# A change to a kernel

A Trainium2 kernel in Tile for eight cores. Each change is traced through the code before it is run; then its result is given, and at the end why.

## The reference

~~~python
import jax, jax.numpy as jnp
from jax import lax
import numpy as np
D_MODEL = 1024
BATCH = 1
SEQ = 512
DEPTH = 1
N_ATTN_HEADS = 8
HEAD_DIM = 64
ATTN_WIDTH = N_ATTN_HEADS * HEAD_DIM
POOL_WIDTH = D_MODEL - ATTN_WIDTH
POOL_WINDOWS = (2, 4, 8, 16)
N_POOL_GROUPS = len(POOL_WINDOWS)
POOL_GROUP = POOL_WIDTH // N_POOL_GROUPS
IN_WIDTH = 3 * ATTN_WIDTH + POOL_WIDTH
MOBA_BLOCK = 256
MOBA_TOPK = 3
QUERY_CHUNK = 32
D_FF = 4 * D_MODEL
EPS = 1e-6
kernel_name = "hymba_moba_pool_sqrelu_block"
def _alibi_slopes(n_heads):
    return jnp.asarray(2.0 ** (-8.0 * np.arange(1, n_heads + 1) / n_heads), dtype=jnp.float32)
def rms_norm(x, g):
    xf = x.astype(jnp.float32)
    y = xf * lax.rsqrt(jnp.mean(xf * xf, axis=-1, keepdims=True) + EPS)
    return (y * g.astype(jnp.float32)).astype(x.dtype)
def moba_attention(q, k, v):
    B, H, S, Dh = q.shape
    nb = -(-S // MOBA_BLOCK)
    pad = nb * MOBA_BLOCK - S
    kp = jnp.pad(k, ((0, 0), (0, 0), (0, pad), (0, 0)))
    vp = jnp.pad(v, ((0, 0), (0, 0), (0, pad), (0, 0)))
    kb = kp.reshape(B, H, nb, MOBA_BLOCK, Dh)
    vb = vp.reshape(B, H, nb, MOBA_BLOCK, Dh)
    slopes = _alibi_slopes(H)
    scale = HEAD_DIM ** -0.5
    counts = jnp.asarray(np.clip(S - np.arange(nb) * MOBA_BLOCK, 1, MOBA_BLOCK), dtype=jnp.float32)
    kmean = kb.astype(jnp.float32).sum(axis=3) / counts[:, None]
    pos = jnp.arange(S)
    qblk = pos // MOBA_BLOCK
    gate = jnp.einsum('bhtd,bhnd->bhtn', q.astype(jnp.float32), kmean)
    past = jnp.arange(nb)[None, :] < qblk[:, None]
    gate = jnp.where(past[None, None], gate, -jnp.inf)
    n_sel = max(1, min(MOBA_TOPK, nb - 1))
    _, sel = lax.top_k(gate, n_sel)
    sel_valid = jnp.arange(n_sel)[None, :] < qblk[:, None]
    nc = S // QUERY_CHUNK
    qc = q.reshape(B, H, nc, QUERY_CHUNK, Dh).transpose(2, 0, 1, 3, 4)
    selc = sel.reshape(B, H, nc, QUERY_CHUNK, n_sel).transpose(2, 0, 1, 3, 4)
    validc = sel_valid.reshape(nc, QUERY_CHUNK, n_sel)
    bi = jnp.arange(B)[:, None, None, None]
    hi = jnp.arange(H)[None, :, None, None]
    blk_off = jnp.arange(MOBA_BLOCK)
    def chunk(args):
        c, q_c, sel_c, valid_c = args
        t = c * QUERY_CHUNK + jnp.arange(QUERY_CHUNK)
        own = t[0] // MOBA_BLOCK
        k_own = lax.dynamic_index_in_dim(kb, own, axis=2, keepdims=False)
        v_own = lax.dynamic_index_in_dim(vb, own, axis=2, keepdims=False)
        s_own = own * MOBA_BLOCK + blk_off
        sc_own = jnp.einsum('bhtd,bhsd->bhts', q_c, k_own).astype(jnp.float32) * scale
        dist_own = (t[:, None] - s_own[None, :]).astype(jnp.float32)
        sc_own = sc_own - slopes[:, None, None] * dist_own[None]
        sc_own = jnp.where((s_own[None, :] <= t[:, None])[None, None], sc_own, -jnp.inf)
        k_sel = kb[bi, hi, sel_c]
        v_sel = vb[bi, hi, sel_c]
        s_sel = sel_c[..., None] * MOBA_BLOCK + blk_off
        sc_sel = jnp.einsum('bhtd,bhtrsd->bhtrs', q_c, k_sel).astype(jnp.float32) * scale
        dist_sel = (t[None, None, :, None, None] - s_sel).astype(jnp.float32)
        sc_sel = sc_sel - slopes[None, :, None, None, None] * dist_sel
        sc_sel = jnp.where(valid_c[None, None, :, :, None], sc_sel, -jnp.inf)
        scores = jnp.concatenate(
            [sc_own, sc_sel.reshape(B, H, QUERY_CHUNK, n_sel * MOBA_BLOCK)], axis=-1)
        p = jax.nn.softmax(scores, axis=-1)
        p_own = p[..., :MOBA_BLOCK].astype(v.dtype)
        p_sel = p[..., MOBA_BLOCK:].reshape(B, H, QUERY_CHUNK, n_sel, MOBA_BLOCK).astype(v.dtype)
        out = (jnp.einsum('bhts,bhsd->bhtd', p_own, v_own)
               + jnp.einsum('bhtrs,bhtrsd->bhtd', p_sel, v_sel))
        return out.astype(q.dtype)
    out = lax.map(chunk, (jnp.arange(nc), qc, selc, validc))
    return out.transpose(1, 2, 0, 3, 4).reshape(B, H, S, Dh)
def multiscale_pool(u, w_pool, pool_scale):
    B, S, _ = u.shape
    ug = u.astype(jnp.float32).reshape(B, S, N_POOL_GROUPS, POOL_GROUP)
    cs = jnp.cumsum(ug, axis=1)
    pos = jnp.arange(S)
    outs = []
    for g, w in enumerate(POOL_WINDOWS):
        c = cs[:, :, g]
        prev = jnp.pad(c, ((0, 0), (w, 0), (0, 0)))[:, :S]
        cnt = jnp.minimum(pos + 1, w).astype(jnp.float32)[None, :, None]
        outs.append((c - prev) / cnt - ug[:, :, g])
    mixed = jnp.stack(outs, axis=2)
    y = jnp.einsum('bsgc,gcd->bsgd', mixed, w_pool.astype(jnp.float32))
    y = y.reshape(B, S, POOL_WIDTH) * pool_scale.astype(jnp.float32)
    return y.astype(u.dtype)
def setup_float32(seed: int = 0) -> dict:
    key = jax.random.key(0)
    ks = jax.random.split(key, 12)
    f32 = jnp.float32
    x = jax.random.normal(ks[0], (BATCH, SEQ, D_MODEL), f32)
    norm_mix = 1.0 + 0.02 * jax.random.normal(ks[1], (DEPTH, D_MODEL), f32)
    w_in = jax.random.normal(ks[2], (DEPTH, D_MODEL, IN_WIDTH), f32) * D_MODEL ** -0.5
    w_pool = jax.random.normal(ks[3], (DEPTH, N_POOL_GROUPS, POOL_GROUP, POOL_GROUP), f32) * POOL_GROUP ** -0.5
    pool_scale = 1.0 + 0.02 * jax.random.normal(ks[4], (DEPTH, POOL_WIDTH), f32)
    w_out = jax.random.normal(ks[5], (DEPTH, D_MODEL, D_MODEL), f32) * D_MODEL ** -0.5
    norm_mlp = 1.0 + 0.02 * jax.random.normal(ks[6], (DEPTH, D_MODEL), f32)
    w_up = jax.random.normal(ks[7], (DEPTH, D_MODEL, D_FF), f32) * D_MODEL ** -0.5
    w_down = jax.random.normal(ks[8], (DEPTH, D_FF, D_MODEL), f32) * D_FF ** -0.5
    norm_final = 1.0 + 0.02 * jax.random.normal(ks[9], (D_MODEL,), f32)
    return {"x": x, "norm_mix": norm_mix, "w_in": w_in, "w_pool": w_pool,
            "pool_scale": pool_scale, "w_out": w_out, "norm_mlp": norm_mlp,
            "w_up": w_up, "w_down": w_down, "norm_final": norm_final}
def reference_float32(x, norm_mix, w_in, w_pool, pool_scale, w_out, norm_mlp, w_up, w_down, norm_final):
    B, S, _ = x.shape
    for l in range(DEPTH):
        h = rms_norm(x, norm_mix[l])
        proj = h @ w_in[l]
        q, k, v, u = jnp.split(proj, [ATTN_WIDTH, 2 * ATTN_WIDTH, 3 * ATTN_WIDTH], axis=-1)
        to_heads = lambda t: t.reshape(B, S, N_ATTN_HEADS, HEAD_DIM).transpose(0, 2, 1, 3)
        a = moba_attention(to_heads(q), to_heads(k), to_heads(v))
        a = a.transpose(0, 2, 1, 3).reshape(B, S, ATTN_WIDTH)
        p = multiscale_pool(u, w_pool[l], pool_scale[l])
        x = x + jnp.concatenate([a, p], axis=-1) @ w_out[l]
        h = rms_norm(x, norm_mlp[l])
        x = x + jnp.square(jax.nn.relu(h @ w_up[l])) @ w_down[l]
    return rms_norm(x, norm_final)
_drawn_inputs = setup_float32
def setup_float32(seed=0):
    import zlib
    import numpy as np
    out = dict(_drawn_inputs(seed))
    spreads = {}
    factors = {'norm_mix': 4.136, 'pool_scale': 13.818, 'norm_mlp': 10.974, 'norm_final': 8.157}
    for name, (base, spread) in spreads.items():
        noise = np.random.default_rng([zlib.crc32(name.encode()), seed]).standard_normal(out[name].shape)
        drawn = base * np.exp(spread * noise) if base else spread * noise
        out[name] = __import__('jax').numpy.asarray(drawn.astype(out[name].dtype))
    for name, factor in factors.items():
        out[name] = (out[name] * factor).astype(out[name].dtype)
    return out
def setup_inputs():
    return {k: jnp.asarray(v).astype(jnp.bfloat16) for k, v in setup_float32(0).items()}
def reference(**inputs):
    out = reference_float32(**{k: v.astype(jnp.float32) for k, v in inputs.items()})
    return jax.tree.map(lambda v: v.astype(jnp.bfloat16), out)
~~~

## The kernel

This version passes the check below.

~~~python
import numpy as np
import ml_dtypes
import concourse.bass as bass
import concourse.tile as tile
from concourse import mybir
from concourse.libnrt import Fabric, PhysicalAddress
from concourse.replica_groups import logical_to_physical_core_id
BF = mybir.dt.bfloat16
F32 = mybir.dt.float32
ALU = mybir.AluOpType
ACT = mybir.ActivationFunctionType
AX = mybir.AxisListType
GROUPS = [list(range(8))]
NEG = -1e30
EPS = 1e-6
def input_shard_spec():
    eight = ("core_a", "core_b", "hbm")
    return {
        "w_out": (None, None, eight),
        "w_up": (None, None, eight),
        "w_down": (None, eight, None),
    }
def _consts():
    i = np.arange(128)
    z = np.zeros((128, 240))
    z[i, 112 + i % 16] = 1.0
    q = (i[:, None] % 16 == i[None, :] % 16).astype(np.float64)
    rest = np.concatenate([z, q], axis=1)
    return rest.astype(ml_dtypes.bfloat16)
def _per_core():
    i = np.arange(128)
    pool = np.zeros((8, 128, 272))
    aug = np.zeros((8, 2, 512))
    k = np.arange(512)
    for c in range(8):
        w = (2, 4, 8, 16)[c // 2]
        s, t = i[:, None], i[None, :]
        inside = (s <= t) & (s > t - w)
        eye = (s == t).astype(np.float64)
        pool[c, :, 0:128] = inside / np.minimum(t + 1, w) - eye
        pool[c, :, 128:256] = inside / w - eye
        t16 = i[None, :16]
        pool[c, :, 256:272] = ((s - 128) > t16 - w) / w
        slope = 2.0 ** -(c + 1)
        aug[c, 0] = slope * (k % 256)
        aug[c, 1] = slope * (k // 256 * 256)
    return pool.astype(ml_dtypes.bfloat16), aug.astype(ml_dtypes.bfloat16)
ORDER = """
tr:0.P.0 sq.A.0 gmix_t:1.P ht:2.P gmix_c.V xT.V.0 G.A rs.G.0 pj:3.P.0 sq.A.1 tr:4.P.1 pc.V.0 tr:5.P.2 sq.A.2
xT.V.1 rs.G.1 tq:6.P.0 xT.V.2 pj:7.P.1 ke.A.0 gate.G.0 rs.G.2 qe.V.0 pk:1.P.0 pc.A.1 s:0.P.0 sq.A.3 gate.G.1
tq:2.P.1 tr:3.P.3 pd.V.0 mx.V.0 ke.V.1 pm:4.P.0 pj:5.P.2 qe.V.1 xT.V.3 ex.A.0 rs.G.3 fp:6.P me.A.0 pc.A.2
g2t:7.P nm.V.0 s:1.P.1 fc.A pj:2.P.3 g2c.V mx.V.1 wof.V ex.A.1 tp:0.P.0 tq:4.P.2 pk:3.P.1 qfc.V pc.A.3 pe.V.0
ke.V.2 nm.V.1 pv:5.P.0 ff:7.P.0 pd.A.1 ce.V.0 tq:6.P.3 ff:1.P.1 qe.V.2 we.A.0 ags.G.0 ke.V.3 tp:0.P.1 pm:2.P.1
qe.V.3 s:3.P.2 pe.V.1 we.A.1 s:5.P.3 me.V.1 mx.V.2 pv:4.P.1 pk:6.P.2 ce.A.1 mx.V.3 ex.A.2 ags.G.1 pd.V.2
wo:7.P.0 ex.A.3 nm.V.2 pm:0.P.3 pm:2.P.2 hs.A.0 me.V.3 tp:1.P.2 sl.A.0 nm.V.3 wo:4.P.1 ahs.G.0 gate.G.2 pe.V.2
tp:3.P.3 me.V.2 pv:6.P.2 x2.V.0 pe.V.3 wk:5.P.0 ce.V.2 hs.A.1 up:0.P.0 kc.A.0 ags.G.2 ahs.G.1 x2.V.1 gate.G.3
aks.G.0 wk:1.P.1 pv:2.P.3 re.A.0 kc.V.1 wo:7.P.2 aks.G.1 ce.V.3 ags.G.3 z.V.0 up:3.P.1 hs.A.2 os.V.0 ahs.G.2
x2.V.2 os.V.1 wk:6.P.2 oq:5.P.0 re.A.1 dn:4.P.0.0 kc.V.2 or.V.0 aks.G.2 z.V.1 dn:1.P.0.1 os.V.2 ye.V.0.0
rrs.G.0.0 dn:0.P.1.0 ye.A.0.1 rrs.G.0.1 dn:2.P.1.1 ye.V.1.0 rd.V.0 rrs.G.1.0 wo:7.P.3 ye.A.1.1 up:6.P.2 hs.A.3
rrs.G.1.1 yv.V.0 ahs.G.3 x2.V.3 yg.V.0 fs.V.0 gos.G.0 rd.V.1 grs.G.0 wk:3.P.3 up:5.P.3 re.A.2 rt.V.0 yv.V.1
fa.A.0 kc.V.3 fs.V.1 aks.G.3 fw.V.0 yg.V.1 grs.G.1 sc.V.0.0 sc.A.0.1 gos.G.1 z.V.2 rt.V.1 os.A.3 dn:4.P.2.1
fa.A.1 re.A.3 fw.V.1 st.D.0.0 sc.V.1.1 sc.A.1.0 st.D.0.1 z.V.3 dn:1.P.2.0 ye.V.2.1 rrs.G.2.1 dn:0.P.3.0
st.D.1.1 ye.A.2.0 rrs.G.2.0 st.D.1.0 dn:2.P.3.1 ye.A.3.0 dn:7.P.3.2 ye.A.3.1 dn:6.P.3.3 rrs.G.3.0 ye.A.3.2
oq:3.P.1 rrs.G.3.1 fi:5.P.2.0 ye.A.3.3 rrs.G.3.2 or.V.1 fi.P.2.1 rrs.G.3.3 fi:4.P.3.0 yv.V.2 fi.P.3.1 fs.V.2
fi.P.3.2 fi.P.3.3 yg.V.2 grs.G.2 yv.V.3 gos.G.2 fs.V.3 yg.V.3 grs.G.3 rt.V.2 gos.G.3 fa.A.2 fw.V.2 rt.V.3
sc.V.2.0 fa.A.3 sc.V.2.1 fw.V.3 sc.V.3.0 sc.V.3.1 st.D.2.0 st.D.2.1 st.D.3.0 st.D.3.1
"""
CH = {0: [(0, 512), (512, 1024)], 1: [(0, 512), (512, 1024)], 2: [(0, 512), (512, 1024)], 3: [(0, 512), (512, 768), (768, 896), (896, 1024)]}
RECV = (0, 1, 2, 3)
LAST = 3
NS = {0: 0, 1: 1, 2: 2, 3: 4}
DRED = (0, 1)
SPL = (0, 1, 2)
FW = {}
def kernel(tc: tile.TileContext, ins: dict, outs: list) -> None:
    nc = tc.nc
    x, w_in, w_pool = ins["x"], ins["w_in"], ins["w_pool"]
    w_out, w_up, w_down = ins["w_out"], ins["w_up"], ins["w_down"]
    out = outs[0]
    rest_np = _consts()
    pool_np, aug_np = _per_core()
    rest_d = nc.inline_tensor(rest_np, name="c_rest")
    pool_d = nc.inline_tensor(pool_np, name="c_pool")
    aug_d = nc.inline_tensor(aug_np, name="c_aug")
    from contextlib import ExitStack
    with ExitStack() as es:
        sb = es.enter_context(tc.sbuf_pool(name="sb", bufs=1))
        ps = es.enter_context(tc.psum_pool(name="ps", bufs=1))
        bank = [0]
        def S(shape, dt, name):
            return sb.tile(shape, dt, name=name)
        def P(shape, dt, name):
            return ps.tile(shape, dt, name=name, tag=f"bank{bank[0]}")
        T4 = range(4)
        first = S([128, 256], BF, "first")
        ident, mask = first[:, 0:128], first[:, 128:256]
        rest = S([128, 368], BF, "rest")
        zsel, qbf = rest[:, 0:240], rest[:, 240:368]
        qf = S([128, 128], F32, "qf")
        x_sb = [S([128, 1024], BF, f"x_sb{t}") for t in T4]
        win = S([128, 8, 256], BF, "win")
        graw = S([128, 128], BF, "graw")
        graw2 = S([128, 128], BF, "graw2")
        gmix = S([128, 8], BF, "gmix")
        gexp = S([128, 8, 128], BF, "gexp")
        gps = S([128, 4], BF, "gps")
        gmlp = S([128, 1], F32, "gmlp")
        gfin = S([128, 128], BF, "gfin")
        poolB = S([128, 272], BF, "poolB")
        kaug = S([128, 512], BF, "kaug")
        qaug = [S([128, 128], BF, f"qaug{t}") for t in T4]
        negm = [S([128, 1], F32, f"negm{t}") for t in T4]
        lsum = [S([128, 1], F32, f"lsum{t}") for t in T4]
        linv = [S([128, 1], F32, f"linv{t}") for t in T4]
        prob = [S([128, 512], BF, f"prob{t}") for t in T4]
        pT = [S([128, 4, 128], BF, f"pT{t}") for t in T4]
        wp = S([128, 4, 128], BF, "wp")
        wpT = S([128, 576], BF, "wpT")
        wcat = S([128, 8, 128], BF, "wcat")
        wop = S([128, 4, 128], BF, "wop")
        wup = S([128, 8, 512], BF, "wup")
        wdn = S([128, 4, 1024], BF, "wdn")
        xT = [S([128, 8, 128], BF, f"xT{t}") for t in T4]
        cat = [S([128, 128], BF, f"cat{t}") for t in T4]
        cat_all = [S([128, 8, 128], BF, f"cat_all{t}") for t in T4]
        hs = [S([128, 128], BF, f"hs{t}") for t in T4]
        x2T = [S([128, 128], BF, f"x2T{t}") for t in T4]
        x2k = [S([128, 128], BF, f"x2k{t}") for t in T4]
        h_all = [S([128, 8, 128], BF, f"h_all{t}") for t in T4]
        x2own = [S([128, 128], BF, f"x2own{t}") for t in T4]
        z = [S([128, 4, 128], BF, f"z{t}") for t in T4]
        ysb = [[S([128, c1 - c0], BF, f"ysb{t}{h}") for h, (c0, c1) in enumerate(CH[t])] for t in T4]
        y_rx = [S([128, 8, 128], BF, f"y_rx{t}") if t in DRED else [S([128, c1 - c0], BF, f"y_rx{t}{h}") for h, (c0, c1) in enumerate(CH[t])] for t in T4]
        fin = [S([128, 128], BF, f"fin{t}") for t in T4]
        o_all = [S([128, 8, 128], BF, f"o_all{t}") for t in T4]
        rstd = [S([128, 1], F32, f"rstd{t}") for t in T4]
        warm = S([128, 512], BF, "warm")
        dummy = S([128, 1], F32, "dummy")
        mhalf = S([128, 1], F32, "mhalf")
        epst = S([128, 1], F32, "epst")
        small = es.enter_context(tc.sbuf_pool(name="small", bufs=4))
        mm = nc.tensor.matmul
        vec, act, pool, dma = nc.vector, nc.scalar, nc.gpsimd, nc.sync.dma_start
        es.enter_context(tc.manual_schedule())
        o_ss = {t: S([128, 8, 1], F32, f"o_ss{t}") for t in RECV}
        pool.memset(first[:], 0.0)
        pool.affine_select(out=ident, in_=ident, compare_op=ALU.not_equal, fill=1.0, base=0, pattern=[[-1, 128]], channel_multiplier=1)
        pool.affine_select(out=mask, in_=mask, compare_op=ALU.is_ge, fill=NEG, base=0, pattern=[[-1, 128]], channel_multiplier=1)
        vec.memset(graw[:], 0.0)
        vec.memset(warm[:], 0.0)
        vec.memset(epst[:], EPS)
        vec.memset(graw2[:], 0.0)
        for t in T4:
            vec.memset(o_all[t][:].rearrange("p c f -> p (c f)").bitcast(F32), 0.0)
        shared = [b[t][:] for b in (cat_all, h_all, x2own, o_all) for t in T4] + [b[:] for t in T4 for b in ([y_rx[t]] if t in DRED else y_rx[t])] + [b[:] for b in o_ss.values()]
        cc = es.enter_context(tc.collective(replica_groups=GROUPS, shared_outs=shared, sems=29))
        sources, owed = [], {}
        def send(k, dst, src, halves=1, **kw):
            n = cc.remote_dma_broadcast_einops(dst, src, remote_sem=cc.sems[k], local_sem=cc.sems[28], **kw)
            sources.append(src)
            owed.setdefault(k, []).append((n, dst))
            if len(owed[k]) == halves:
                cc.wait_inc(cc.sems[k], sum(n for n, d in owed[k]), acquire=[d for n, d in owed[k]])
        xr = x[0].rearrange("(t p) d -> p t d", p=128)
        winr = w_in[0].rearrange("(c p) n -> p c n", p=128)
        wupr = w_up[0].rearrange("(c p) f -> p c f", p=128)
        wdnr = w_down[0].rearrange("(m p) n -> p m n", p=128)
        for half in (slice(0, 512), slice(512, 1024)):
            nc.scalar.dma_start(out=x_sb[0][:, half], in_=xr[:, 0, half])
        nc.scalar.dma_start(out=graw[0:8, :], in_=ins["norm_mix"][0].rearrange("(c p) -> c p", p=128))
        pid = nc.sync.partition_id()
        ptid = nc.tensor.partition_id()
        def load_win(s):
            dma(out=win[:, :, 64 * s:64 * s + 64], in_=winr[:, :, bass.ds(pid * 64 + 512 * s, 64)])
        load_win(0)
        load_win(1)
        dma(out=x_sb[1][:], in_=xr[:, 1, :])
        dma(out=kaug[64:66, :], in_=aug_d[bass.ds(pid, 1), :, :].rearrange("o r k -> (o r) k"))
        dma(out=x_sb[2][:], in_=xr[:, 2, :])
        load_win(2)
        load_win(3)
        dma(out=x_sb[3][:], in_=xr[:, 3, :])
        dma(out=poolB[:], in_=pool_d[bass.ds(pid, 1), :, :].rearrange("o p k -> (o p) k"))
        dma(out=wp[:], in_=w_pool[0].rearrange("g c d -> c g d"))
        dma(out=graw2[0:4, :], in_=ins["pool_scale"][0].rearrange("(c p) -> c p", p=128))
        dma(out=graw2[4:5, :], in_=ins["norm_mlp"][0:1, bass.ds(pid * 128, 128)])
        dma(out=wop[:], in_=w_out[0][512:1024].rearrange("(g p) n -> p g n", p=128))
        dma(out=wcat[0:64, :, :], in_=w_out[0][0:512].rearrange("(j p) n -> p j n", p=64))
        dma(out=rest[:], in_=rest_d[:, :])
        dma(out=gfin[:], in_=ins["norm_final"].rearrange("(c o p) -> c o p", o=1, p=128).to_broadcast([8, 16, 128]))
        act.activation(dummy[:], epst[:], ACT.Exp)
        pw = P([128, 512], F32, "pw")
        for i in range(2):
            mm(pw[:], lhsT=warm[:, 0:128], rhs=warm[:], start=True, stop=True)
        pool.memset(mhalf[:], -0.5)
        for t in T4:
            pool.memset(qaug[t][64:96, :], 1.0)
        pool.memset(wpT[:, 0:64], 0.0)
        junk = S([128, 1024], BF, "junk")
        ssx = [S([128, 1], F32, f"ssx{t}") for t in T4]
        sse = [S([128, 1], F32, f"sse{t}") for t in T4]
        qkvu = [S([128, 256], BF, f"qkvu{t}") for t in T4]
        vu_sb = [qkvu[t][:, 128:256] for t in T4]
        relu = [S([128, 4, 128], BF, f"relu{t}") for t in T4]
        sso = S([128, 4], F32, "sso")
        meo = S([128, 4], F32, "meo")
        r2 = S([128, 4], F32, "r2")
        ysum = [S([128, 128], F32, f"ysum{t}") for t in T4]
        yv = [S([128, 128], F32, f"yv{t}") for t in T4]
        ssf = S([128, 4], F32, "ssf")
        mef = S([128, 4], F32, "mef")
        rsf = S([128, 4], F32, "rsf")
        osc = {t: S([128, 1024], BF, f"osc{t}") for t in RECV}
        junkv = S([128, 128], BF, "junkv")
        ph = {}
        def copy(e, dst, srcp):
            if e == "V":
                vec.tensor_copy(dst, srcp)
            else:
                act.copy(dst, srcp)
        def gmix_t(e):
            ph["g"] = P([128, 128], BF, "pg")
            nc.tensor.transpose(ph["g"][:], graw[:], ident)
        def ht(e):
            p = P([128, 512], F32, "ph")
            for i in range(4):
                mm(p[:], lhsT=warm[:, 0:128], rhs=warm[:], start=True, stop=True)
        def gmix_c(e):
            vec.tensor_copy(gmix[:], ph["g"][:, 0:8])
        def G(e):
            copy(e, gexp[:], gmix[:].unsqueeze(2).to_broadcast([128, 8, 128]))
        def sq(e, t):
            act.activation(junk[:], x_sb[t][:], ACT.Square, scale=1.0 / 32, accum_out=ssx[t][:])
        def rs(e, t):
            pool.tensor_scalar(sse[t][:], ssx[t][:], EPS, None, op0=ALU.add)
            pool.tensor_tensor(rstd[t][:], sse[t][:], mhalf[:], op=ALU.pow)
        def tr(e, t):
            pt = ph["tr", t] = P([128, 8, 128], BF, "pt")
            for c in range(8):
                nc.tensor.transpose(pt[:, c, :], x_sb[t][:, 128 * c:128 * c + 128], ident)
        def xT_(e, t):
            gain = gmix[:].unsqueeze(2).to_broadcast([128, 8, 128]) if t == 0 else gexp[:]
            vec.tensor_tensor(xT[t][:], ph["tr", t][:], gain, op=ALU.mult)
        def pj(e, t):
            if t in SPL:
                return pjh(t, 0)
            p = ph["pj", t] = P([128, 256], F32, "pj")
            for c in range(8):
                mm(p[:], lhsT=xT[t][:, c, :], rhs=win[:, c, :], start=c == 0, stop=c == 7)
        def pjh(t, k):
            p = ph["pj", t, k] = P([128, 128], F32, "pj")
            for c in range(8):
                mm(p[:], lhsT=xT[t][:, c, :], rhs=win[:, c, 128 * k:128 * k + 128], start=c == 0, stop=c == 7)
        def pch(e, t, k):
            dst, src = qkvu[t][:, 128 * k:128 * k + 128], ph["pj", t, k][:]
            if e == "V":
                vec.tensor_scalar(dst, src, rstd[t][:], None, op0=ALU.mult)
            else:
                act.activation(dst, src, ACT.Copy, scale=rstd[t][:])
        def pk(e, t):
            pjh(t, 1)
        def pd(e, t):
            pch(e, t, 1)
        def pc(e, t):
            if t in SPL:
                return pch(e, t, 0)
            if e == "V":
                vec.tensor_scalar(qkvu[t][:], ph["pj", t][:], rstd[t][:], None, op0=ALU.mult)
            else:
                act.activation(qkvu[t][:], ph["pj", t][:], ACT.Copy, scale=rstd[t][:])
        def tq(e, t):
            ph["tq", t] = P([128, 128], BF, "tq")
            nc.tensor.transpose(ph["tq", t][:], qkvu[t][:, 0:128], ident)
        def qe(e, t):
            vec.tensor_scalar(qaug[t][0:64, :], ph["tq", t][0:64, :], 0.125, None, op0=ALU.mult)
        def ke(e, t):
            copy(e, kaug[0:64, 128 * t:128 * t + 128], ph["tq", t][64:128, :])
        def s(e, t):
            p = ph["s", t] = P([128, 512], F32, "p_s")
            n = 128 * (t + 1)
            mm(p[:, 0:n], lhsT=qaug[t][0:66, :], rhs=kaug[0:66, 0:n], start=True, stop=False)
            mm(p[:, n - 128:n], lhsT=ident, rhs=mask, start=False, stop=True)
        def mx(e, t):
            vec.tensor_reduce(negm[t][:], ph["s", t][:, 0:128 * (t + 1)], axis=AX.X, op=ALU.max, negate=True)
        def ex(e, t):
            n = 128 * (t + 1)
            act.activation(prob[t][:, 0:n], ph["s", t][:, 0:n], ACT.Exp, bias=negm[t][:], accum_out=lsum[t][:])
        def nm(e, t):
            n = 128 * (t + 1)
            vec.reciprocal(linv[t][:], lsum[t][:])
            vec.tensor_scalar(prob[t][:, 0:n], prob[t][:, 0:n], linv[t][:], None, op0=ALU.mult)
        def tp(e, t):
            p = ph["tp", t] = P([128, 4, 128], BF, "p_t")
            for j in range(t + 1):
                nc.tensor.transpose(p[:, j, :], prob[t][:, 128 * j:128 * j + 128], ident)
        def pe(e, t):
            vec.tensor_copy(pT[t][:, 0:t + 1, :], ph["tp", t][:, 0:t + 1, :])
        def pm(e, t):
            p = ph["pm", t] = P([128, 128], F32, "pm")
            mm(p[:], lhsT=vu_sb[t], rhs=poolB[:, 0:128] if t == 0 else poolB[:, 128:256], start=True, stop=t == 0)
            if t:
                mm(p[:, 0:16], lhsT=vu_sb[t - 1], rhs=poolB[:, 256:272], start=False, stop=True)
        def me(e, t):
            copy(e, cat[t][64:128, :], ph["pm", t][64:128, :])
        def pv(e, t):
            p = ph["pv", t] = P([128, 128], F32, "po")
            for j in range(t + 1):
                mm(p[:], lhsT=vu_sb[j], rhs=pT[t][:, j, :], start=j == 0, stop=j == t)
        def ce(e, t):
            copy(e, cat[t][0:64, :], ph["pv", t][0:64, :])
        def ag_s(e, t):
            send(t, cat_all[t][:], cat[t][:], repeat="R p f -> S p R f")
        def g2t(e):
            ph["g2"] = P([128, 128], BF, "pg2")
            nc.tensor.transpose(ph["g2"][:], graw2[:], ident)
        def g2c(e):
            vec.tensor_copy(gps[:], ph["g2"][:, 0:4])
            vec.tensor_copy(gmlp[:], ph["g2"][:, 4:5])
        def wof(e):
            vec.tensor_tensor(wop[:], wop[:], gps[:].unsqueeze(2).to_broadcast([128, 4, 128]), op=ALU.mult)
        def fp(e):
            ph["fp"] = P([128, 4, 128], BF, "pp")
            for g in T4:
                nc.tensor.transpose(ph["fp"][:, g, :], wp[:, g, :], ident)
        def fc(e):
            copy(e, wpT[:, 64:576], ph["fp"][:].rearrange("p g d -> p (g d)"))
        def ff(e, h):
            pf = ph["ff", h] = P([128, 4, 128], F32, "pf")
            for i in range(4):
                j = 4 * h + i
                mm(pf[:, i, :], lhsT=wpT[:, 64 * j:64 * j + 128], rhs=wop[:, j // 2, :], start=True, stop=True)
        def we(e, h):
            copy(e, wcat[64:128, 4 * h:4 * h + 4, :], ph["ff", h][64:128, :, :])
        def gate(e, i):
            if i < 2:
                pool.memset(wup[0:1, 4 * i:4 * i + 4, 0:1], 0.0)
                for c in (4 * i, 4 * i + 2):
                    dma(out=wup[:, c:c + 2, :], in_=wupr[:, c:c + 2, :])
            else:
                pool.memset(wdn[0:1, 2 * i - 4:2 * i - 2, 0:1], 0.0)
                for m in (2 * i - 4, 2 * i - 3):
                    dma(out=wdn[:, m, :], in_=wdnr[:, m, :])
        def qfc(e):
            vec.tensor_copy(qf[:], qbf)
        def wo(e, t):
            p = ph["wo", t] = P([128, 128], F32, "p_w")
            mm(p[:], lhsT=x_sb[t][:, bass.ds(ptid * 128, 128)], rhs=ident, start=True, stop=False)
            for j in range(8):
                mm(p[:], lhsT=wcat[:, j, :], rhs=cat_all[t][:, j, :], start=False, stop=j == 7)
        def hs_(e, t):
            act.activation(hs[t][:], ph["wo", t][:], ACT.Copy, scale=gmlp[:])
        def x2(e, t):
            vec.tensor_copy(x2T[t][:], ph["wo", t][:])
        def ah_s(e, t):
            send(4 + t, h_all[t][:], hs[t][:], repeat="R p f -> S p R f")
        def wk(e, t):
            ph["wk", t] = P([128, 128], BF, "p_w2")
            nc.tensor.transpose(ph["wk", t][:], x2T[t][:], ident)
        def kc(e, t):
            copy(e, x2k[t][:], ph["wk", t][:])
        def ak_s(e, t):
            send(8 + t, x2own[t][:], x2k[t][:], rearrange="R (S a) f -> S (R a) f")
        def sumsq(e, src, acc):
            if e == "A":
                act.activation(junk[:, 0:128], src, ACT.Square, scale=1.0 / 32, accum_out=acc)
            else:
                vec.scalar_tensor_tensor(junkv[:], src, 1.0 / 1024, src, op0=ALU.mult, op1=ALU.mult, accum_out=acc)
        def os_(e, t):
            sumsq(e, x2own[t][:], sso[:, t:t + 1])
        def oq(e, g):
            p = ph["oq", g] = P([128, 2], F32, "p_q")
            mm(p[:], lhsT=qf[:], rhs=sso[:, 2 * g:2 * g + 2], start=True, stop=True)
        def or_(e, g):
            r = slice(2 * g, 2 * g + 2)
            vec.tensor_scalar(meo[:, r], ph["oq", g][:], EPS, None, op0=ALU.add)
            vec.reciprocal(r2[:, r], meo[:, r])
        def up(e, t):
            p = ph["up", t] = P([128, 4, 128], F32, "p_u")
            for m in range(4):
                for c in range(8):
                    mm(p[:, m, :], lhsT=wup[:, c, 128 * m:128 * m + 128], rhs=h_all[t][:, c, :], start=c == 0, stop=c == 7)
        def re(e, t):
            act.activation(relu[t][:], ph["up", t][:], ACT.Relu)
        def z_(e, t):
            vec.tensor_tensor(z[t][:], relu[t][:], relu[t][:], op=ALU.mult)
        def dn(e, t, h):
            c0, c1 = CH[t][h]
            p = ph["dn", t, h] = P([128, c1 - c0], F32, "p_d")
            for m in range(4):
                mm(p[:], lhsT=z[t][:, m, :], rhs=wdn[:, m, c0:c1], start=m == 0, stop=m == 3)
        def ye(e, t, h):
            copy(e, ysb[t][h][:], ph["dn", t, h][:])
        def rr_s(e, t, h):
            c0, c1 = CH[t][h]
            if t in DRED:
                send(12 + NS[t], y_rx[t][c0 // 8:c1 // 8, :, :], ysb[t][h][:], halves=2, rearrange="R (S a) (c f) -> S (c a) R f",
                     sizes={"f": 128, "a": 16})
            else:
                send(12 + NS[t] + h, y_rx[t][h][:], ysb[t][h][:], rearrange="R (S a) f -> S (R a) f")
        def fi(e, t, h):
            c0, c1 = CH[t][h]
            if h == 0:
                ph["fi", t] = P([128, 128], F32, "p_r")
            for c in range(c0 // 128, c1 // 128):
                mm(ph["fi", t][:], lhsT=zsel[:, 112 - 16 * c:240 - 16 * c], rhs=y_rx[t][h][:, 128 * c - c0:128 * c - c0 + 128], start=c == 0, stop=c == 7)
        def rd(e, t):
            vec.tensor_reduce(ysum[t][:], y_rx[t][:].rearrange("p r f -> p f r"), axis=AX.X, op=ALU.add)
        def yv_(e, t):
            src = ysum[t] if t in DRED else ph["fi", t]
            vec.scalar_tensor_tensor(yv[t][:], src[:], r2[:, t:t + 1], x2own[t][:], op0=ALU.mult, op1=ALU.add)
        def fs(e, t):
            sumsq(e, yv[t][:], ssf[:, t:t + 1])
        def fq(e, g):
            w = FW[g]
            p = ph["fq", g] = P([128, w], F32, "p_q2")
            mm(p[:], lhsT=qf[:], rhs=ssf[:, g:g + w], start=True, stop=True)
        def fa(e, g):
            w = FW.get(g, 1)
            src = ph["fq", g][:] if g in FW else mef[:, g:g + 1]
            act.activation(mef[:, g:g + w], src, ACT.Sqrt, bias=epst[:])
        def fw(e, g):
            w = FW.get(g, 1)
            vec.reciprocal(rsf[:, g:g + w], mef[:, g:g + w])
        def fn(e, t):
            vec.scalar_tensor_tensor(fin[t][:], yv[t][:], rsf[:, t:t + 1], gfin[:], op0=ALU.mult, op1=ALU.mult)
        def yg(e, t):
            vec.tensor_tensor(fin[t][:], yv[t][:], gfin[:], op=ALU.mult)
        def go_s(e, t):
            for arm in tc.SwitchCoreId([mybir.EngineType.Pool], n=128):
                rank = arm.logical % 8
                root = PhysicalAddress.from_phys(logical_to_physical_core_id(arm.logical - rank, arm.node_id_4))
                mask = Fabric.Trn2.reachable_engines(arm.pa.rid, arm.pa.se_id, root.rid, root.se_id)
                engines = [i for i in range(16) if mask >> i & 1]
                cc.remote_dma_fused([
                    bass.RemoteDMATransfer(
                        dma_engine_mask=sum(1 << i for i in engines[c::8]), src=fin[t][16 * c:16 * c + 16, :],
                        dst=bass.Dst(o_all[t][16 * rank:16 * rank + 16, c, :], rid=root.rid, pnc=root.pnc, write_sem=cc.sems[20 + t].sem))
                    for c in range(8)], local_sem=cc.sems[28])
                if t == LAST:
                    cc.wait_inc(cc.sems[28], 4 * len(engines) + 16 * len(sources),
                                acquire_for_writing=sources + [b[:] for b in fin], block_collective=True)
                if rank == 0:
                    cc.wait_inc(cc.sems[20 + t], 4 * 16 + 4 * 8, acquire=[o_all[t][:]])
        def gr_s(e, t):
            send(24 + RECV.index(t), o_ss[t][:], ssf[:, t:t + 1], repeat="R (c a) f -> S (R a) c f", sizes={"a": 16})
        def rt(e, t):
            vec.tensor_reduce(mef[:, t:t + 1], o_ss[t][:].rearrange("p c f -> p (c f)"), axis=AX.X, op=ALU.add)
        def sl(e, t):
            act.activation(dummy[:], epst[:], ACT.Sqrt)
        def sc(e, t, h):
            src = o_all[t][:, 4 * h:4 * h + 4, :].rearrange("p c f -> p (c f)")
            dst = osc[t][:, 512 * h:512 * h + 512]
            if e == "V":
                vec.tensor_scalar(dst, src, rsf[:, t:t + 1], None, op0=ALU.mult)
            else:
                act.activation(dst, src, ACT.Copy, scale=rsf[:, t:t + 1])
        def st(e, t, h=None):
            for b in TOUCH.pop(t, ()):
                nc.sync.keepalive_nop([nc.sync.lower_ap(b)])
            rows = out[0].rearrange("(t p) d -> p t d", p=128)[:, t, :]
            if h is None:
                for arm in tc.SwitchCoreId([mybir.EngineType.SP], n=128):
                    if arm.logical % 8 == 0:
                        dma(out=rows, in_=o_all[t][:].rearrange("p c f -> p (c f)"))
            else:
                piece = slice(512 * h, 512 * h + 512)
                if t == 3:
                    return dma(out=rows[:, piece], in_=osc[t][:, piece])
                for arm in tc.SwitchCoreId([mybir.EngineType.SP], n=128):
                    if arm.logical % 8 == 0:
                        dma(out=rows[:, piece], in_=osc[t][:, piece])
        steps = {"hs": hs_, "os": os_, "or": or_, "z": z_, "yv": yv_, "xT": xT_, "ags": ag_s, "ahs": ah_s, "aks": ak_s,
                 "rrs": rr_s, "gos": go_s, "gmix_t": gmix_t, "ht": ht, "gmix_c": gmix_c, "G": G, "sq": sq, "rs": rs, "tr": tr, "pj": pj, "pc": pc, "tq": tq, "rd": rd, "yg": yg, "grs": gr_s, "sc": sc,
                 "qe": qe, "ke": ke, "s": s, "mx": mx, "ex": ex, "nm": nm, "tp": tp,
                 "pe": pe, "pm": pm, "me": me, "pv": pv, "ce": ce, "g2t": g2t, "g2c": g2c, "wof": wof, "fp": fp, "fc": fc,
                 "ff": ff, "we": we, "gate": gate, "wo": wo, "x2": x2, "wk": wk, "kc": kc, "oq": oq, "up": up, "re": re,
                 "dn": dn, "ye": ye, "fi": fi, "fs": fs, "fq": fq, "fa": fa, "fw": fw, "fn": fn, "st": st, "qfc": qfc, "rt": rt, "sl": sl, "pk": pk, "pd": pd}
        TOUCH = {
            0: [b[:] for t in T4 for b in (cat_all[t], h_all[t], x2own[t])] + [y_rx[t][:] for t in DRED],
            2: [b[:] for t in T4 if t not in DRED for b in y_rx[t]],
            3: [b[:] for b in o_ss.values()],
        }
        for step in ORDER.split():
            f, e, *k = step.split(".")
            f, _, b = f.partition(":")
            bank[0] = int(b) if b else 0
            steps[f](e, *[int(i) for i in k])
~~~

## The check

Each version is built for the chip and then run in the instruction-level simulator with its race detector on. The run must end, and the outputs must be finite and agree with the reference within bounds. A version can fail by a data race, a semaphore race, a deadlock, NaN or inf, wrong values, a read of memory that it has not written, or a refusal by the build. The simulator fills memory that was never written with NaN and refuses most reads of bytes that still belong to an earlier tile. Tile gives a tile its slot at its first write; tiles of one tag take their slots in the order in which the code first writes them, while other ready work may be reordered; a deadlock over slots is found when the kernel is built.

## Change 1, to the kernel above

~~~diff
--- before.py
+++ after.py
@@ -154,7 +154,7 @@
             vec.memset(o_all[t][:].rearrange("p c f -> p (c f)").bitcast(F32), 0.0)
         shared = [b[t][:] for b in (cat_all, h_all, x2own, o_all) for t in T4] + [b[:] for t in T4 for b in ([y_rx[t]] if t in DRED else y_rx[t])] + [b[:] for b in o_ss.values()]
         cc = es.enter_context(tc.collective(replica_groups=GROUPS, shared_outs=shared, sems=29))
-        sources, owed = [], {}
+        sources, owed, stored = [], {}, {}
         def send(k, dst, src, halves=1, **kw):
             n = cc.remote_dma_broadcast_einops(dst, src, remote_sem=cc.sems[k], local_sem=cc.sems[28], **kw)
             sources.append(src)
@@ -455,33 +455,32 @@
             else:
                 act.activation(dst, src, ACT.Copy, scale=rsf[:, t:t + 1])
         def st(e, t, h=None):
-            for b in TOUCH.pop(t, ()):
-                nc.sync.keepalive_nop([nc.sync.lower_ap(b)])
             rows = out[0].rearrange("(t p) d -> p t d", p=128)[:, t, :]
             if h is None:
                 for arm in tc.SwitchCoreId([mybir.EngineType.SP], n=128):
                     if arm.logical % 8 == 0:
-                        dma(out=rows, in_=o_all[t][:].rearrange("p c f -> p (c f)"))
-            else:
-                piece = slice(512 * h, 512 * h + 512)
+                        dma(out=rows, in_=osc[t][:])
+            else:
+                halves = [slice(512 * i, 512 * i + 512) for i in (0, 1)]
                 if t == 3:
-                    return dma(out=rows[:, piece], in_=osc[t][:, piece])
+                    return dma(out=rows[:, halves[h]], in_=osc[t][:, halves[h]])
+                if t not in stored:
+                    stored[t] = h
+                    return
                 for arm in tc.SwitchCoreId([mybir.EngineType.SP], n=128):
                     if arm.logical % 8 == 0:
-                        dma(out=rows[:, piece], in_=osc[t][:, piece])
+                        for i in (stored[t], h):
+                            dma(out=rows[:, halves[i]], in_=osc[t][:, halves[i]])
         steps = {"hs": hs_, "os": os_, "or": or_, "z": z_, "yv": yv_, "xT": xT_, "ags": ag_s, "ahs": ah_s, "aks": ak_s,
                  "rrs": rr_s, "gos": go_s, "gmix_t": gmix_t, "ht": ht, "gmix_c": gmix_c, "G": G, "sq": sq, "rs": rs, "tr": tr, "pj": pj, "pc": pc, "tq": tq, "rd": rd, "yg": yg, "grs": gr_s, "sc": sc,
                  "qe": qe, "ke": ke, "s": s, "mx": mx, "ex": ex, "nm": nm, "tp": tp,
                  "pe": pe, "pm": pm, "me": me, "pv": pv, "ce": ce, "g2t": g2t, "g2c": g2c, "wof": wof, "fp": fp, "fc": fc,
                  "ff": ff, "we": we, "gate": gate, "wo": wo, "x2": x2, "wk": wk, "kc": kc, "oq": oq, "up": up, "re": re,
                  "dn": dn, "ye": ye, "fi": fi, "fs": fs, "fq": fq, "fa": fa, "fw": fw, "fn": fn, "st": st, "qfc": qfc, "rt": rt, "sl": sl, "pk": pk, "pd": pd}
-        TOUCH = {
-            0: [b[:] for t in T4 for b in (cat_all[t], h_all[t], x2own[t])] + [y_rx[t][:] for t in DRED],
-            2: [b[:] for t in T4 if t not in DRED for b in y_rx[t]],
-            3: [b[:] for b in o_ss.values()],
-        }
         for step in ORDER.split():
             f, e, *k = step.split(".")
             f, _, b = f.partition(":")
             bank[0] = int(b) if b else 0
             steps[f](e, *[int(i) for i in k])
+        for b in [b[t] for t in T4 for b in (cat_all, h_all, x2own, o_ss)] + [b for t in T4 for b in ([y_rx[t]] if t in DRED else y_rx[t])]:
+            nc.sync.keepalive_nop([nc.sync.lower_ap(b[:])])
~~~

### Trace

1. Hunks, in order.
   - Hunk 1 adds a dict `stored` beside `sources` and `owed`. No buffer or semaphore is touched.
   - Hunk 2a removes the `TOUCH.pop` loop of `keepalive_nop` from `st`.
   - Hunk 2b changes the `h is None` branch from `o_all[t]` to `osc[t]`.
   - Hunk 2c makes the first `st` call of tiles 0 to 2 only note its half. The second call issues both half stores inside one `SwitchCoreId` on SP. Tile 3 still stores each half at once, outside any switch.
   - Hunk 2d deletes the `TOUCH` table.
   - Hunk 2e adds a loop after the ORDER loop that issues the keepalive nops on SP. No PSUM bank, pool tag, tile shape or collective semaphore index changes.

2. `stored`: is the name bound where `st` uses it? It is bound in `sources, owed, stored = [], {}, {}`, in the body of `kernel`, before `st` is defined. `st` only assigns items (`stored[t] = h`), so the name stays a closure reference. Three names take three values. Closed.

3. The `h is None` branch: is it reached? Every `st` entry in ORDER has two indices (`st.D.0.0` through `st.D.3.1`), so `h` is always 0 or 1. The edited `osc[t][:]` line is dead code.

4. The deferred store, by hand. The `st` entries in ORDER come as 0.0, 0.1, 1.1, 1.0, 2.0, 2.1, 3.0, 3.1.
   - Trip 0.0: `0 not in stored`, so `stored[0] = 0` and the call returns.
   - Trip 0.1: the switch issues i = 0 then i = 1, columns 0:512 and 512:1024 of `osc[0]`, into rows 0 to 127.
   - Trip 1.1: `stored[1] = 1`. Trip 1.0: the switch issues i = 1 then i = 0.
   - Trips 2.0 and 2.1: same as tile 0.
   - Trips 3.0 and 3.1: two plain DMAs.
   Each tile has exactly two calls, so no half is left unissued and none is issued twice. The destinations are disjoint column halves, so the two DMAs in flight need no order between them. The order 1 then 0 does not alter values.

5. Is every half written before it is stored? `sc.V.0.0` and `sc.A.0.1` precede `st.D.0.0`. `sc.V.1.1` and `sc.A.1.0` precede `st.D.0.1`, and so precede `st.D.1.0`. `sc.V.2.0`, `sc.V.2.1`, `sc.V.3.0` and `sc.V.3.1` precede `st.D.2.0`. At each issuing call both halves of `osc[t]` therefore have writers already in the trace, which gives two read-after-write edges per switch: for tiles 0 and 1 one on VectorE and one on ScalarE, for tile 2 both on VectorE. Could a later write overtake the read? `osc` has one tile per `t`, and `sc` runs once per half, so nothing rewrites it. No data hazard appears here.

6. Two DMAs in one arm: can their completions confuse a wait? The Trainium skill's DMA page warns that two DMAs in flight sharing one semaphore let an intermediate count pass for a finished transfer. Nothing in the kernel reads `out` afterwards and nothing rewrites `osc`, so no instruction depends on the data of one of the two stores alone. Only the end of the kernel needs both, and that needs their full total, not an intermediate value. How completion counts of arms not taken are balanced is not in the printed lines. The rank-0 arms are 16 of the 128, and on each core exactly one arm runs. `go_s` already places several instructions in an arm, among them a `wait_inc` only where `rank == 0`, so an arm with uneven contents is a form the code already contains. That does not prove the two-DMA case, but it leaves no printed line that breaks it.

7. The removed keepalives: what ordering did they supply? With `TOUCH`, key 0 made SP touch `cat_all`, `h_all`, `x2own` and `y_rx[0..1]` before the first store; key 2 touched the pieces of `y_rx[2..3]`; key 3 touched `o_ss`. Did any store rely on that? A store reads `osc`, which `sc` writes from `o_all` and `rsf`. `sc` is a VectorE or ScalarE instruction with its own edges to `fw` and to the `acquire=[o_all[t][:]]` wait. None of the stores reads a touched buffer, so the nops carried no operand of a store.

8. The new keepalive set against the old one.
   - First list: `b[t] for t in T4 for b in (cat_all, h_all, x2own, o_ss)`, 16 tiles. `o_ss` is a dict keyed by `RECV = (0, 1, 2, 3)`, so `o_ss[t]` exists for each t.
   - Second list: `[y_rx[t]]` for t in 0, 1 gives 2 tiles; `y_rx[2]` gives 2 pieces; `y_rx[3]` gives 4. Total 8.
   - Together 24 tiles. Old: 12 + 2 under key 0, 6 under key 2, 4 under key 3, also 24. The sets are equal, and `b[:]` on each is a full access pattern.
   The rebinding of `b` in the outer loop happens after its last use as the bank string.

9. Are those buffers still live and written at the end? Each pool is entered through `es`, and the new loop is indented inside `with ExitStack() as es`, so tiles and collective are still open. Every one is a destination of `send`, whose `wait_inc(..., acquire=...)` was traced earlier: `ags`, `ahs` and `aks` for t 0 to 3, `rrs` for all pieces, `grs.G.0` to `grs.G.3`. `y_rx[0..1]` reach `halves=2` after both `rrs` calls. A nop that counts as a read finds initialised bytes. `bufs=1` with distinct names means no other tile claims those slots in between.

10. Can moving the nops to the tail produce a cycle? On SP the sequence is now: input loads, the four `gate` loads, the switches for tiles 0, 1 and 2, the two tile-3 stores, then 24 nops. The waits behind the nops (arrivals on Pool, readers on PE, VectorE and ScalarE) depend on no store: no instruction after `gate.G.3` consumes a result of SP. Remote peers send from Pool, not from SP. Delaying the tile-0 store until 0.1, or the nops until the end, blocks only SP itself. The block on `cc.sems[28]` counts `sources`, which this change leaves alone.

11. Cores other than rank 0: tiles 0 to 2 are skipped as before, and tile 3 is stored from `osc[3]`, scaled from the zeroed `o_all[3]` by a finite `rsf`. No NaN route is added.

12. Weighing. No race, cycle, unwritten read or illegal operand follows from the printed lines. The riskiest new access is the pair of `osc[t]` reads inside one switch arm; it is closed by both `sc` steps preceding the issuing `st` in ORDER and by `for i in (stored[t], h)` covering both halves once. What remains open is the builder's accounting for two DMAs in a conditional arm and for nops at the tail. Forecast: the version should pass.

Verdict before the run: it passes the check (chance of passing: 88 in 100).

### Result

The version passed the check.

## Why change 1 passed

A near version gave wrong values:

~~~text
AssertionError: relative error 7.963556e-01 > 2e-2
assert 0.7963556410756837 < 0.02
~~~

From that version to this one:

~~~diff
--- before.py
+++ after.py
@@ -211,5 +211,5 @@
         mef = S([128, 4], F32, "mef")
         rsf = S([128, 4], F32, "rsf")
-        osc = S([128, 1024], BF, "osc")
+        osc = {t: S([128, 1024], BF, f"osc{t}") for t in RECV}
         junkv = S([128, 128], BF, "junkv")
         ph = {}
@@ -450,5 +450,5 @@
         def sc(e, t, h):
             src = o_all[t][:, 4 * h:4 * h + 4, :].rearrange("p c f -> p (c f)")
-            dst = osc[:, 512 * h:512 * h + 512]
+            dst = osc[t][:, 512 * h:512 * h + 512]
             if e == "V":
                 vec.tensor_scalar(dst, src, rsf[:, t:t + 1], None, op0=ALU.mult)
@@ -462,5 +462,14 @@
                         dma(out=rows, in_=osc[t][:])
             else:
-                dma(out=rows[:, 512 * h:512 * h + 512], in_=osc[:, 512 * h:512 * h + 512])
+                halves = [slice(512 * i, 512 * i + 512) for i in (0, 1)]
+                if t == 3:
+                    return dma(out=rows[:, halves[h]], in_=osc[t][:, halves[h]])
+                if t not in stored:
+                    stored[t] = h
+                    return
+                for arm in tc.SwitchCoreId([mybir.EngineType.SP], n=128):
+                    if arm.logical % 8 == 0:
+                        for i in (stored[t], h):
+                            dma(out=rows[:, halves[i]], in_=osc[t][:, halves[i]])
         steps = {"hs": hs_, "os": os_, "or": or_, "z": z_, "yv": yv_, "xT": xT_, "ags": ag_s, "ahs": ah_s, "aks": ak_s,
                  "rrs": rr_s, "gos": go_s, "gmix_t": gmix_t, "ht": ht, "gmix_c": gmix_c, "G": G, "sq": sq, "rs": rs, "tr": tr, "pj": pj, "pc": pc, "tq": tq, "rd": rd, "yg": yg, "grs": gr_s, "sc": sc,
~~~

The riskiest point is holding back a store. Change 1 makes the half named in the first `st` call of each of tiles 0 to 2 wait for the second call, so later `sc` steps may lie between a half's write and its store. `osc = {t: S([128, 1024], BF, f"osc{t}") for t in RECV}` keeps this right: each half of `osc[t]` has one writer, so a late store still reads its own tile.

The near version has one `osc`, written with `dst = osc[:, 512 * h:512 * h + 512]` and stored from the same bytes. ORDER has `sc.A.0.1`, then `sc.V.1.1`, then `st.D.0.1`, so rows of tile 0, columns 512:1024, receive tile 1. It also has `sc.V.2.0`, `sc.V.2.1`, `sc.V.3.0`, `sc.V.3.1`, then `st.D.2.0` and `st.D.2.1`, so both halves of tile 2 receive tile 3.

Three of eight half tiles are wrong. The values are finite and every access is ordered, so likely for this reason the message is `relative error 7.963556e-01` and no race. Dependencies follow the order in which the code writes the accesses, so each store reads the last `sc` written before it. The near version's missing `SwitchCoreId` is not needed for this; tile 3 stores without it in the passing version.

Moving the keepalives kept all 24 tiles covered.

The trace in hindsight. The forecast was right. Step 5 decided it: "`osc` has one tile per `t`, and `sc` runs once per half, so nothing rewrites it". The near run confirms that this carries the result.

Step 6 is loose in "places several instructions in an arm, among them a `wait_inc` only where `rank == 0`": that call declares a count that the readers of `acquire=` wait for, itself executing nothing. Step 10 is false in "arrivals on Pool": only the `block_collective=True` wait runs on Pool; the others hold the readers of `acquire=`. Also false there is "no instruction after `gate.G.3` consumes a result of SP": the `dn` matmuls read `wdn`, loaded by SP; none consumes a store. The "four `gate` loads" of that step are eight DMAs, two in each of the four `gate` steps; this changes nothing in its conclusion.

Steps 6 and 12 left the two-DMA arm and the tail nops open; the pass settles both for the checker. Chip: not run.

To carry over. When a store is postponed or batched, list in written order every write to its source bytes between the fill and the new store point; where Tile orders every access, one such write to the same bytes of a shared staging buffer gives finite wrong values without a race.
